# A change to a kernel

A Trainium2 kernel in Tile. Each change is traced through the code before it is run; then its result is given, and at the end why.

## The inputs

From the reference program:

~~~python
D_MODEL = 1024
BATCH = 1
SEQ = 1024
DEPTH = 1
ATT_HEADS = 8
ATT_KV_HEADS = 2
ATT_HEAD_DIM = 64
ATT_GROUP = ATT_HEADS // ATT_KV_HEADS
ATT_Q_DIM = ATT_HEADS * ATT_HEAD_DIM
ATT_KV_DIM = ATT_KV_HEADS * ATT_HEAD_DIM
WINDOW = 128
ATT_BLOCK = 128
ROPE_DIM = ATT_HEAD_DIM // 4
ROPE_THETA = 500000.0
GLA_HEADS = 4
GLA_KEY_DIM = D_MODEL // 2
GLA_VAL_DIM = D_MODEL
GLA_DK = GLA_KEY_DIM // GLA_HEADS
GLA_DV = GLA_VAL_DIM // GLA_HEADS
GLA_GATE_RANK = 16
GLA_GATE_NORM = 16.0
GLA_CHUNK = 64
N_EXPERTS = 16
EXPERT_FF = D_MODEL
CAPACITY_FACTOR = 2
PLE_DIM = 256
EPS = 1e-6
IN_SIZES = (ATT_Q_DIM, ATT_KV_DIM, ATT_KV_DIM,
            GLA_KEY_DIM, GLA_KEY_DIM, GLA_VAL_DIM, GLA_VAL_DIM,
            GLA_GATE_RANK, GLA_GATE_RANK, D_MODEL, D_MODEL)
IN_DIM = ATT_Q_DIM + 2 * ATT_KV_DIM + 2 * GLA_KEY_DIM + 2 * GLA_VAL_DIM + 2 * GLA_GATE_RANK + 2 * D_MODEL
kernel_name = "hybrid_swa_gla_ecmoe_block"
_drawn_inputs = setup_inputs
def setup_inputs(seed: int = 0) -> dict:
    key = jax.random.key(seed)
    ks = jax.random.split(key, 32)
    f32 = jnp.float32
    L, D = DEPTH, D_MODEL
    def w(k, shape, fan_in):
        return jax.random.normal(k, shape, f32) * (fan_in ** -0.5)
    def gain(k, shape):
        return 1.0 + 0.1 * jax.random.normal(k, shape, f32)
    x = jax.random.normal(ks[0], (BATCH, SEQ, D), f32)
    p = jax.random.normal(ks[1], (L, BATCH, SEQ, PLE_DIM), f32)
    offsets = jax.random.randint(ks[2], (BATCH, 1), 0, 1024, dtype=jnp.int32)
    positions = jnp.arange(SEQ, dtype=jnp.int32)[None, :] + offsets
    return {
        "x": x,
        "p": p,
        "positions": positions,
        "norm_mix": gain(ks[3], (L, D)),
        "w_in": w(ks[4], (L, D, IN_DIM), D),
        "gla_gate_up_fwd": w(ks[5], (L, GLA_GATE_RANK, GLA_KEY_DIM), GLA_GATE_RANK),
        "gla_gate_bias_fwd": 1.0 + 0.5 * jax.random.normal(ks[6], (L, GLA_KEY_DIM), f32),
        "gla_gate_up_bwd": w(ks[7], (L, GLA_GATE_RANK, GLA_KEY_DIM), GLA_GATE_RANK),
        "gla_gate_bias_bwd": 1.0 + 0.5 * jax.random.normal(ks[8], (L, GLA_KEY_DIM), f32),
        "attn_sink": 0.5 * jax.random.normal(ks[9], (L, ATT_HEADS), f32),
        "gla_norm": gain(ks[10], (L, GLA_VAL_DIM)),
        "w_branch_attn": w(ks[11], (L, ATT_Q_DIM, D), ATT_Q_DIM),
        "w_branch_gla": w(ks[12], (L, GLA_VAL_DIM, D), GLA_VAL_DIM),
        "w_out": w(ks[13], (L, D, D), D),
        "norm_ffn": gain(ks[14], (L, D)),
        "w_router": w(ks[15], (L, D, N_EXPERTS), D),
        "w_exp_gate": w(ks[16], (L, N_EXPERTS, D, EXPERT_FF), D),
        "w_exp_up": w(ks[17], (L, N_EXPERTS, D, EXPERT_FF), D),
        "w_exp_down": w(ks[18], (L, N_EXPERTS, EXPERT_FF, D), EXPERT_FF),
        "norm_ple": gain(ks[19], (L, D)),
        "w_ple_gate": w(ks[20], (L, D, D), D),
        "w_ple": w(ks[21], (L, PLE_DIM, D), PLE_DIM),
        "norm_final": gain(ks[22], (D,)),
    }
def setup_inputs(seed=0):
    import zlib
    import numpy as np
    out = dict(_drawn_inputs(seed))
    spreads = {}
    factors = {'attn_sink': 8.0, 'norm_ple': 3.221}
    for name, (base, spread) in spreads.items():
        noise = np.random.default_rng([zlib.crc32(name.encode()), seed]).standard_normal(out[name].shape)
        drawn = base * np.exp(spread * noise) if base else spread * noise
        out[name] = __import__('jax').numpy.asarray(drawn.astype(out[name].dtype))
    for name, factor in factors.items():
        out[name] = (out[name] * factor).astype(out[name].dtype)
    return out
~~~

## The kernel

This version passes the check below. Parts that the changes do not touch are left out, as marked.

~~~python
import math
from contextlib import ExitStack
import concourse.bass as bass
import concourse.tile as tile
from concourse import mybir
from concourse._compat import with_exitstack
F32 = mybir.dt.float32
F32R = mybir.dt.float32r
BF16 = mybir.dt.bfloat16
I32 = mybir.dt.int32
U8 = mybir.dt.uint8
AF = mybir.ActivationFunctionType
ALU = mybir.AluOpType
PSUM = bass.MemoryType.PSUM
DRAM = bass.MemoryType.DRAM
X = mybir.AxisListType.X
T = 1024
NT = 8
D = 1024
KC = 8
EPS = 1e-6
NE = 16
INV_FREQ = [float(500000.0 ** (-i / 8.0)) for i in range(8)]
C_QA, C_KA, C_QG, C_KG, C_VG, C_RG, C_Z, C_GA, C_GG = 0, 512, 768, 1280, 1792, 2816, 3840, 3872, 4896
# ... lines 25 to 31 left out
):
# ... lines 33 to 37 left out
    norm_ple, w_pg, w_ple = norm_ple[0], w_pg[0], w_ple[0]
    out = out[0]
    def pool(name, bufs=1, side=None, space=None):
        kw = {}
        if side:
            kw["side"] = side
        if space is not None:
            kw["space"] = space
        if space != DRAM:
            kw["reuse_waits"] = "tile"
        return tc.tile_pool(name=name, bufs=bufs, **kw)
    def dump(name, ap):
        if dbg is not None and name in dbg:
            nc.sync.dma_start(dbg[name], ap)
    const = ctx.enter_context(pool("const"))
    small = ctx.enter_context(pool("small", bufs=3))
    dram = ctx.enter_context(pool("dram", space=DRAM))
    ps = ctx.enter_context(pool("ps", bufs=2, space=PSUM))
    wraw = ctx.enter_context(pool("wraw", bufs=2))
    BUFS = {"mm": 2, "tr": 2, "a": 2, "b": 2}
    def bank(tag="mm"):
        return ps.tile([128, 512], F32, tag=tag, name="ps_" + tag, bufs=BUFS[tag])
    def bcast_row(ap1d, n):
        return bass.AP(tensor=ap1d.tensor, offset=ap1d.offset, ap=[[0, 128], [1, n]])
    def split(hi, lo, src, eng=nc.vector):
        return nc.scalar.copy(hi, src), eng.tensor_sub(lo, src, hi)
    def mm3(out_ps, sh, sl, mh, ml, start, stop):
        nc.tensor.matmul(out_ps, sh, mh, start=start, stop=False)
        nc.tensor.matmul(out_ps, sh, ml, start=False, stop=False)
        nc.tensor.matmul(out_ps, sl, mh, start=False, stop=stop)
    def rstd_of(ssum, n, n_col=1, sp=None):
        sp = sp or small
        eng = nc.vector
        shape = [128, n_col]
        v = sp.tile(shape, F32, name=f"rs_v{n_col}")
        eng.tensor_scalar(v, ssum, 1.0 / n, EPS, op0=ALU.mult, op1=ALU.add)
        y = sp.tile(shape, F32, name=f"rs_y{n_col}")
        t = sp.tile(shape, F32, name=f"rs_t{n_col}")
        eng.tensor_scalar(t.bitcast(I32), v.bitcast(I32), 1, None, op0=ALU.logical_shift_right)
# ... lines 77 to 89 left out
    ident = const.tile([128, 128], F32, name="ident")
# ... lines 91 to 93 left out
    warm = const.tile([128, 1], F32, name="warm")
    nc.vector.memset(warm, 0.0)
    nc.scalar.activation(warm, warm, AF.Sin)
    zero = const.tile([128, 512], BF16, name="zero")
    nc.vector.memset(zero, 0.0)
    def keep_warm(n, cols):
        for _ in range(n):
            nc.tensor.matmul(bank("b")[:, 0:cols], zero[:, 0:128], zero[:, 0:cols], start=True, stop=True)
# ... lines 102 to 104 left out
    aT_h = aT_pool.tile([128, KC, T], F32R, name="aT_h")
    aT_l = aT_pool.tile([128, KC, T], F32R, name="aT_l")
    sT = ExitStack()
    tmpc = sT.enter_context(pool("tmpc"))
    gst = tmpc.tile([32, 128], F32, name="gst")
# ... lines 110 to 114 left out
    posi = tmpc.tile([8, 128], I32, name="posi")
    nc.scalar.dma_start(posi, positions.rearrange("(c p) -> c p", p=128))
    sinkb = const.tile([128, 8], F32, name="sinkb")
    nc.scalar.dma_start(sinkb, bcast_row(sink, 8))
    posf = tmpc.tile([8, 128], F32, name="posf")
# ... lines 120 to 123 left out
    cols = const.tile([128, 40], F32, name="cols")
    nc.vector.tensor_copy(cols, pt[:, 0:40])
    gnorm, nfcol, plcol, posc = cols[:, 0:8], cols[:, 16:24], cols[:, 24:32], cols[:, 32:40]
    cosT = const.tile([128, 8, 8], F32, name="cosT")
    sinT = const.tile([128, 8, 8], F32, name="sinT")
    jp = tmpc.tile([128, 128], I32, name="jp")
    nc.gpsimd.iota(jp, pattern=[[1, 128]], base=0, channel_multiplier=-1)
    bmask = const.tile([128, 128], U8, name="bmask")
    nc.vector.tensor_scalar(bmask, jp, 0.0, None, op0=ALU.is_lt)
    tri = const.tile([128, 128], BF16, name="tri")
    nc.vector.tensor_scalar(tri, jp, 0.0, None, op0=ALU.is_ge)
    ones = const.tile([128, 128], BF16, name="ones")
    nc.gpsimd.memset(ones, 1.0)
    iot = const.tile([128, 128], BF16, name="iot")
    nc.gpsimd.iota(iot, pattern=[[1, 128]], base=1, channel_multiplier=0, allow_small_or_imprecise_dtypes=True)
    tok = const.tile([128, NT, 2], BF16, name="tok")
    nc.gpsimd.iota(tok[:, :, 0], pattern=[[128, NT]], base=0, channel_multiplier=0, allow_small_or_imprecise_dtypes=True)
    nc.gpsimd.iota(tok[:, :, 1], pattern=[[0, NT]], base=0, channel_multiplier=1, allow_small_or_imprecise_dtypes=True)
    posT = const.tile([128, NT, NE], BF16, name="posT")
    sT.close()
    whl = ctx.enter_context(pool("whl", bufs=4))
    def piece(loads, kc=KC, n=256, hl=None, cuts=1, eng=nc.vector):
        raw = wraw.tile([128, kc, n], F32, tag="raw", name="raw")
        h, l = [(hl or whl).tile([128, kc, n], F32R, tag=x if hl else "hi", name=x) for x in ("wh", "wl")]
        for i in range(cuts):
            ks = slice(i * kc // cuts, (i + 1) * kc // cuts)
            for c0, ap in loads:
                nc.sync.dma_start(raw[:, ks, c0:c0 + ap.shape[1]], ap.rearrange("(c p) n -> p c n", p=128)[:, ks])
        for i in range(cuts):
            ks = slice(i * kc // cuts, (i + 1) * kc // cuts)
            split(h[:, ks], l[:, ks], raw[:, ks], eng)
        return h, l
    def proj_tok(ps_ap, w, t, c0, n):
        tt = slice(t * 128, (t + 1) * 128)
        for k in range(KC):
            mm3(ps_ap, aT_h[:, k, tt], aT_l[:, k, tt], w[0][:, k, c0:c0 + n], w[1][:, k, c0:c0 + n],
                k == 0, k == KC - 1)
    def proj_T(ps_ap, w, half, c0, src=None, nk=KC):
        sh, sl = src or (aT_h, aT_l)
        tt = slice(half * 512, half * 512 + 512)
        for k in range(nk):
            mm3(ps_ap, w[0][:, k, c0:c0 + 128], w[1][:, k, c0:c0 + 128], sh[:, k, tt], sl[:, k, tt],
                k == 0, k == nk - 1)
    sZ = ExitStack()
    zp = sZ.enter_context(pool("zp"))
    em = zp.tile([128, 4, 2, 8], F32, name="em")
    sg_d = dram.tile([2, D, T], F32, name="sg_d")
    m1_d = dram.tile([D, T], F32, name="m1_d")
    oT_d = dram.tile([D, T], F32, name="oT_d")
    b_d = dram.tile([4, 4, 128, 512], F32, name="b_d")
    def gate_piece(g, q):
        base = (C_GA, C_GG)[g]
        return piece([(0, w_in[:, base + q * 256: base + (q + 1) * 256])])
# ... lines 177 to 194 left out
    new_sg = lambda: gp.tile([128, 2, 512], F32, tag="sgr", name="sgr", bufs=2)
    kT_h = atA.tile([128, 2, T], F32R, name="kT_h", bufs=1)
    kT_l = atA.tile([128, T], F32R, name="kT_l", bufs=1)
    va = atA.tile([128, NT, 128], F32, name="va", bufs=1)
    identb = atA.tile([128, 128], BF16, name="identb", bufs=1)
    nc.vector.tensor_copy(identb, ident)
    amask = atA.tile([128, 2, 128], BF16, name="amask", bufs=1)
# ... lines 202 to 206 left out
    nsink = atA.tile([128, 8], F32, name="nsink", bufs=1)
    nc.vector.tensor_scalar(nsink, sinkb, -1.0, None, op0=ALU.mult)
    def rope(dst, t, nh, pre):
        v = dst.rearrange("p (h d) -> p h d", d=64)
        t1, t2 = v[:, :, 0:8], v[:, :, 8:16]
        cs = cosT[:, t].unsqueeze(1).to_broadcast([128, nh, 8])
        sn = sinT[:, t].unsqueeze(1).to_broadcast([128, nh, 8])
        tm = [atA.tile([128, nh, 8], F32, name=f"{pre}{i}", bufs=1) for i in range(4)]
        nc.vector.tensor_tensor(tm[0], t1, cs, op=ALU.mult)
        nc.vector.tensor_tensor(tm[1], t2, sn, op=ALU.mult)
        nc.vector.tensor_tensor(tm[2], t2, cs, op=ALU.mult)
        nc.vector.tensor_tensor(tm[3], t1, sn, op=ALU.mult)
        nc.vector.tensor_sub(t1, tm[0], tm[1])
        nc.vector.tensor_add(t2, tm[2], tm[3])
    def kv_tile(t):
        pq = bank("mm")
        proj_tok(pq[:, 0:256], w_kv, t, 0, 256)
        nc.vector.tensor_copy(va[:, t], pq[:, 128:256])
        kt = atA.tile([128, 128], F32, name="kt", bufs=1)
        nc.scalar.copy(kt, pq[:, 0:128])
        rope(kt, t, 2, "rk")
        return kt
    def k_turned(t, kt):
        pt = bank("a")
        tt = slice(t * 128, (t + 1) * 128)
        nc.tensor.transpose(pt[:, 0:128], kt, ident)
        for g in range(2):
            r, o = [slice(i * 64, i * 64 + 64) for i in (g, 1 - g)]
            nc.scalar.copy(kT_h[r, g, tt], pt[r, 0:128])
            nc.gpsimd.tensor_copy(kT_h[o, g, tt], kT_h[r, g, tt])
            nc.vector.tensor_sub(kT_l[r, tt], pt[r, 0:128], kT_h[r, g, tt])
    qts, qT, w_q = [], {}, []
    def q_proj(t):
        qt = qtp.tile([128, 512], F32, name="qt")
        pq = bank("b")
        for g in range(2):
            proj_tok(pq[:, g * 256:(g + 1) * 256], w_q[g], t, 0, 256)
        nc.scalar.copy(qt.rearrange("p (c g d) -> p g c d", g=2, d=64),
                       pq.rearrange("p (g c d) -> p g c d", g=2, d=64))
        rope(qt, t, 8, "rq")
        qts.append(qt)
    with pool("wqp") as wqp, pool("pro", bufs=2) as pro, pool("pro1") as pro1:
        nmix = gp.tile([128, D], F32, tag="sgr", name="nmix", bufs=2)
        ss = pro1.tile([128, NT], F32, name="ssx")
        xts = []
        def load_x(t):
            xt = pro.tile([128, D], F32, name="xt", bufs=4)
            nc.sync.dma_start(xt, x[t * 128:(t + 1) * 128])
            xts.append(xt)
# ... lines 256 to 264 left out
        def norm_tile(t):
            if t + 4 < NT:
                load_x(t + 4)
            if t in (0, 1, 2, 4, 6):
                grp = range(t, t + (2 if t > 1 else 1))
                for u in grp:
                    junk = pro.tile([128, D], F32, name="a")
# ... lines 272 to 275 left out
            a = pro.tile([128, D], F32, name="a")
# ... lines 277 to 284 left out
        def rotary():
            invf = pro1.tile([128, 8], F32, name="invf")
            for i in range(8):
                nc.vector.memset(invf[:, i:i + 1], INV_FREQ[i])
            ang = pro1.tile([128, 8, 8], F32, name="ang")
            nrd = pro1.tile([128, 8, 8], F32, name="nrd")
            nc.vector.tensor_tensor(ang, posc.unsqueeze(2).to_broadcast([128, 8, 8]),
                                    invf.unsqueeze(1).to_broadcast([128, 8, 8]), op=ALU.mult)
            MAGIC = 12582912.0
# ... lines 294 to 316 left out
    zT = zu.tile([128, T], F32R, name="zT")
    U = zu.tile([128, 2, 512], F32R, name="U")
    def z_proj():
        with pool("zw") as zw:
            wz = zw.tile([128, KC, 128], F32, name="wz")
# ... lines 322 to 325 left out
            wz_h = zw.tile([128, KC, 128], F32R, name="wz_h")
            wz_l = zw.tile([128, KC, 128], F32R, name="wz_l")
# ... lines 328 to 335 left out
            U0 = zw.tile([128, 2, 512], F32, name="U0")
# ... lines 337 to 343 left out
            ul = zw.tile([128, 2, 512], F32, name="ul")
            nc.vector.tensor_sub(ul, U0, U)
            pidx = zw.tile([128, 1], I32, name="pidx")
            nc.gpsimd.iota(pidx, pattern=[[0, 1]], base=0, channel_multiplier=1)
            lowm = zw.tile([128, 1], F32, name="lowm")
            nc.vector.tensor_scalar(lowm, pidx, 97.0, None, op0=ALU.is_equal)
            him = zw.tile([128, 1], F32, name="him")
# ... lines 351 to 357 left out
    with pool("lp") as lp:
        one = lp.tile([128, 128], F32, name="one")
        nc.gpsimd.memset(one, 1.0)
        for h in range(4):
            if h in (1, 3):
                gate_proj(0, h // 2 + 1, new_sg)
            lt = lp.tile([128, 4, 512], F32, name="lt", bufs=2)
            lm = lp.tile([128, 4, 512], F32, name="lm", bufs=2)
# ... lines 366 to 374 left out
            mid = small.tile([128, 4, 2, 2], F32, name="mid")
# ... lines 376 to 392 left out
    def q_tile(t):
        pt = bank("tr")
        for c in range(4):
            nc.tensor.transpose(pt[:, c * 128:(c + 1) * 128], qts[t][:, c * 128:(c + 1) * 128], ident)
        qhl = ap2.tile([128, 2, 4, 128], F32R, name="qT")
        pt = pt.rearrange("p (c t) -> p c t", c=4)
        for g in range(2):
            r, o = [slice(i * 64, i * 64 + 64) for i in (g, 1 - g)]
            nc.scalar.copy(qhl[r, g], pt[r])
            nc.vector.tensor_sub(qhl[o, g], pt[r], qhl[r, g])
        qT[t] = qhl
    atT = {}
    def attn_block(b):
        lo_b, hi_b = max(0, b - 1), min(NT - 1, b + 1)
        nk = hi_b - lo_b + 1
        if b % 4 == 0:
            atT[b // 4] = (ap2.tile([128, 4, 512], F32R, name="atT_h", bufs=1),
                           ap2.tile([128, 4, 512], F32R, name="atT_l", bufs=1))
# ... lines 411 to 415 left out
        for cp in range(2):
            cs = slice(2 * cp, 2 * cp + 2)
            sm = [[ap2.tile([128, 384], F32, name="sm", bufs=6) for _ in range(2)] for _ in range(2)]
            nmx = small.tile([128, 2, 2], F32, name="nmx")
            den = small.tile([128, 2, 2], F32, name="den")
# ... lines 421 to 439 left out
            es = small.tile([128, 2, 2], F32, name="es")
            nc.vector.tensor_add(es, sinks[0][:, :, cs], nmx)
            nc.scalar.activation(es, es, AF.Exp)
            rd = small.tile([128, 2, 2], F32, name="rd")
# ... lines 444 to 450 left out
            for j in range(nk):
# ... lines 452 to 456 left out
                pT = ap2.tile([128, 512], F32, name="PT", bufs=3)
# ... lines 458 to 464 left out
    def m1_half(half, q):
        wba_v = w_ba.rearrange("(g c d) n -> g d c n", g=2, d=64)
        hs = slice(half * 512, half * 512 + 512)
        raw = wraw.tile([128, 4, 512], F32, tag="raw", name="raw")
        for g in range(2):
            nc.sync.dma_start(raw[g * 64:(g + 1) * 64], wba_v[g][:, :, q * 512:(q + 1) * 512])
        wh, wl = [whl.tile([128, 4, 512], F32R, tag="hi", name=x) for x in ("wh", "wl")]
        split(wh, wl, raw)
        for c2 in range(2):
            sg = gp.tile([128, 2, 512], F32, tag="sgr", name="sgr", bufs=2)
            rows = slice(q * 512 + c2 * 256, q * 512 + c2 * 256 + 256)
            nc.sync.dma_start(sg, sg_d[0, rows, hs].rearrange("(c p) t -> p c t", p=128))
            for c in range(2):
                pm = bank("mm")
                proj_T(pm, (wh, wl), 0, (c2 * 2 + c) * 128, src=atT[half], nk=4)
                nc.vector.scalar_tensor_tensor(sg[:, c], sg[:, c], 1.0, pm, op0=ALU.add, op1=ALU.mult)
            nc.gpsimd.dma_start(m1_d[rows, hs].rearrange("(c p) t -> p c t", p=128), sg)
    fill = {2: [lambda: gate_proj(0, 3, new_sg)], 3: [lambda: gate_proj(1, 0, new_sg)], 4: [lambda: gate_proj(1, 1, new_sg)], 5: [lambda: m1_half(0, 0)], 6: [lambda: m1_half(0, 1)]}
    q_tile(0)
# ... lines 484 to 493 left out
    sB.close()
    sC = ExitStack()
    g1 = sC.enter_context(pool("g1"))
    g2 = sC.enter_context(pool("g2"))
    gnh = g2.tile([128, 8], F32, name="gnh")
    nc.vector.tensor_scalar(gnh, gnorm, 0.5, None, op0=ALU.mult)
    def gla_head(h):
        hc = slice(h * 128, (h + 1) * 128)
        w_v = piece([(0, w_in[:, C_VG + h * 256:C_VG + (h + 1) * 256])])
        v_h = g2.tile([128, NT, 256], F32R, name="v_h")
        v_l = g1.tile([128, NT, 256], F32R, name="v_l")
        for u in range(4):
# ... lines 506 to 508 left out
            tt = slice(2 * (3 - u), 2 * (3 - u) + 2)
            split(v_h[:, tt], v_l[:, tt], pv)
        w_qk = piece([(0, w_in[:, C_QG + h * 128:C_QG + (h + 1) * 128]),
                      (128, w_in[:, C_KG + h * 128:C_KG + (h + 1) * 128])])
        egm = g2.tile([128, 2, 8], F32, name="egm", bufs=2)
        Q = {}
        def half_qk(half):
            qr = g1.tile([128, 512], F32, name="qr")
            kr = g1.tile([128, 512], F32, name="kr")
            pq = bank()
            proj_T(pq, w_qk, half, 0)
            nc.scalar.mul(qr, pq, 128.0 ** -0.5)
            pk = bank()
            proj_T(pk, w_qk, half, 128)
            nc.scalar.copy(kr, pk)
            return qr, kr
        def quarter(u, qr, kr):
            ls = slice((u % 2) * 256, (u % 2) * 256 + 256)
            b = g1.tile([128, 512], F32, name="b", bufs=2)
            nc.sync.dma_start(b, b_d[h, u])
            ep = g1.tile([128, 2, 256], F32, name="ep", bufs=2)
            en = g1.tile([128, 2, 256], F32, name="en", bufs=2)
# ... lines 531 to 539 left out
            qf = (g2.tile([128, 256], F32R, name="qf_h", bufs=4), g2.tile([128, 256], F32R, name="qf_l", bufs=4))
            qb = (g1.tile([128, 256], F32R, name="qb_h", bufs=2), g1.tile([128, 256], F32R, name="qb_l", bufs=2))
            split(qf[0], qf[1], ep[:, 0])
            split(qb[0], qb[1], ep[:, 1])
            pt = bank("tr")
            for i in range(4):
                nc.tensor.transpose(pt[:, i * 128:(i + 1) * 128],
                                    en.rearrange("p d l -> p (d l)")[:, i * 128:(i + 1) * 128], ident)
            ktk = (g1.tile([128, 2, 2, 128], F32R, name="ktk_h", bufs=2),
                   g1.tile([128, 2, 2, 128], F32R, name="ktk_l", bufs=2))
            pt4 = pt.rearrange("p (d c l) -> p d c l", d=2, c=2)
            split(ktk[0], ktk[1], pt4)
            Q[u] = (qf, qb, ep, en, ktk)
        kvf = g2.tile([128, 7, 256], F32, name="kvf")
        oa = g2.tile([128, NT, 256], F32, name="oa")
        def state(prev, f, kv):
            w = g2.tile([128, 256], F32, name="st", bufs=2)
            if prev is None:
                nc.vector.tensor_copy(w, kv)
            else:
                nc.vector.scalar_tensor_tensor(w, prev[0], prev[1], kv, op0=ALU.mult, op1=ALU.add)
            sh = g2.tile([128, 256], F32R, name="sh", bufs=2)
            sl = g2.tile([128, 256], F32R, name="sl", bufs=2)
            nc.scalar.mul(sh, w, f)
            nc.vector.scalar_tensor_tensor(sl, w, f, sh.bitcast(F32), op0=ALU.mult, op1=ALU.subtract)
            return (w, f), (sh, sl)
        st, sp = None, None
        hq = {}
        def ensure(u):
            if u in Q:
                return
            if u // 2 not in hq:
                hq[u // 2] = half_qk(u // 2)
            quarter(u, *hq[u // 2])
        AM = {}
        def intra(u):
# ... lines 576 to 582 left out
            am = g2.tile([128, 2, 128], F32, name="am")
# ... lines 584 to 586 left out
            amh = g1.tile([128, 2, 128], F32R, name="amh")
            aml = g1.tile([128, 2, 128], F32R, name="aml")
            split(amh, aml, am)
            AM[u] = amh, aml
        intra(3)
        for u in (3, 2, 1, 0):
            qf, qb, _, _, ktk = Q[u]
            amh, aml = AM[u]
            po = bank("b").rearrange("p (a n) -> p a n", a=2)
            for j in (1, 0):
                n = 2 * u + j
# ... lines 598 to 600 left out
                if n > 0:
                    mm3(pk[:, 1], ktk[0][:, 1, j], ktk[1][:, 1, j], v_h[:, n], v_l[:, n], True, True)
                    ensure((n - 1) // 2)
                    f = small.tile([128, 1], F32, name="fb")
                    nc.vector.tensor_mul(f, egm[:, 1, n:n + 1], em[:, h, 1, n - 1:n])
                    st, sp = state(st, f, pk[:, 1])
                if n < 7:
                    mm3(pk[:, 0], ktk[0][:, 0, j], ktk[1][:, 0, j], v_h[:, n], v_l[:, n], True, True)
                    nc.scalar.copy(kvf[:, n], pk[:, 0])
                if j == 0 and u:
                    intra(u - 1)
                mm3(po[:, j], amh[:, j], aml[:, j], v_h[:, n], v_l[:, n], True, old is None)
                if old is not None:
                    mm3(po[:, j], qb[0][:, ls], qb[1][:, ls], old[0], old[1], False, True)
            nc.scalar.copy(oa[:, 2 * u:2 * u + 2], po)
        w_r = piece([(0, w_in[:, C_RG + h * 256:C_RG + (h + 1) * 256])])
        w_g = gate_piece(1, 3) if h == 3 else None
        st, sp = None, None
        for n in range(1, 8):
            f = small.tile([128, 1], F32, name="ff")
            nc.vector.tensor_mul(f, egm[:, 0, n - 1:n], em[:, h, 0, n:n + 1])
            st, sp = state(st, f, kvf[:, n - 1])
            po = bank("b")
            qf = Q[n // 2][0]
            ls = slice((n % 2) * 128, (n % 2) * 128 + 128)
            mm3(po[:, 0:256], qf[0][:, ls], qf[1][:, ls], sp[0], sp[1], True, True)
            nc.vector.tensor_add(oa[:, n], po[:, 0:256], oa[:, n])
        rT = g2.tile([128, 2, T], F32, name="rT")
        for c in range(2):
            for half in range(2):
                pr = bank()
                proj_T(pr, w_r, half, c * 128)
                th = g2.tile([128, 512], F32, name="th")
# ... lines 634 to 636 left out
        dst = rT if h < 3 else wraw.tile([128, 2, T], F32, tag="raw", name="raw")
        ss = small.tile([128, NT], F32, name="ss8")
        for n in range(NT):
            jk = g2.tile([128, 256], F32, tag="am", name="jk")
# ... lines 641 to 653 left out
        if h < 3:
            nc.gpsimd.dma_start(oT_d[h * 256:(h + 1) * 256].rearrange("(c p) t -> p c t", p=128), rT)
        return dst, w_g
    for h in range(4):
        oT_last, w_g = gla_head(h)
    sC.close()
    sZ.close()
    rawX = ctx.enter_context(pool("rawX", bufs=2))
    rawA = ctx.enter_context(pool("rawA", bufs=4))
    rawB = ctx.enter_context(pool("rawB", bufs=2))
    rawE = ctx.enter_context(pool("rawE", bufs=2))
    def slot(p, shape, dt=F32):
        return p.tile([128, *shape], dt, tag="hi" if p is whl else "raw", name="slot")
    def parts(raw, shape, pools, eng=nc.vector):
        hi, lo = [slot(p, shape, F32R) for p in pools]
        nc.scalar.copy(hi, raw)
        if eng is None:
            nc.vector.tensor_sub(lo[:, 0:2], raw[:, 0:2], hi[:, 0:2])
            nc.gpsimd.tensor_sub(lo[:, 2:4], raw[:, 2:4], hi[:, 2:4])
        else:
            eng.tensor_sub(lo, raw, hi)
        return hi, lo
    last_load = [None]
    def loaded(p, shape, ap, queue=nc.sync):
        raw = slot(p, shape)
        last_load[0] = queue.dma_start(raw, ap.rearrange("(c p) n -> p c n", p=128)).ins
        return raw
    def mpiece(w, k0, c0, rawp, pools, eng=nc.vector, gain=None, queue=nc.sync):
        raw = loaded(rawp, (4, 512), w[k0 * 128:(k0 + 4) * 128, c0:c0 + 512], queue)
        if gain is None:
            return parts(raw, (4, 512), pools, eng)
        hi, lo = [slot(p, (4, 512), F32R) for p in pools]
        for k in range(4):
            g = gain[:, k0 + k:k0 + k + 1]
            nc.scalar.mul(hi[:, k], raw[:, k], g)
            nc.vector.scalar_tensor_tensor(lo[:, k], raw[:, k], g, hi[:, k].bitcast(F32), op0=ALU.mult, op1=ALU.subtract)
        return hi, lo
    LL, AA = (whl, whl), (rawA, rawA)
    def bg_load(q, p):
        return loaded(p, (KC, 256), w_bg[:, q * 256:(q + 1) * 256])
    bg = [parts(bg_load(0, rawX), (KC, 256), LL)]
    oT = []
    for h, rp in enumerate((rawX, wraw, rawX)):
        oT.append(parts(loaded(rp, (2, T), oT_d[h * 256:(h + 1) * 256]), (2, T), AA if h < 2 else (rawB, rawB)))
    after_oT = last_load[0]
    oT.append(parts(oT_last, (2, T), (rawE, rawE)))
    with pool("sgp", bufs=2, side="right") as sgp:
        gate_proj(1, 3, lambda: [sgp.tile([128, 512], F32, name="sgh") for _ in range(2)], w_g)
    sA.close()
    rawC = ctx.enter_context(pool("rawC", bufs=4, side="right"))
    sM = ExitStack()
    mg = sM.enter_context(pool("mg", bufs=2, side="right"))
    mT = [slot(rawC, (KC, 256)) for _ in range(4)]
    for q in range(4):
        if q + 1 < 4:
            bg.append(parts(bg_load(q + 1, wraw if q == 0 else rawX), (KC, 256), LL))
        wh, wl = bg[q]
        rows = slice(q * 256, q * 256 + 256)
        sg2, m12, pms = [], [], {}
        for half in range(2):
            hs = slice(half * 512, half * 512 + 512)
            sg = mg.tile([128, 2, 512], F32, name="sg2")
            m1 = mg.tile([128, 2, 512], F32, name="m1r")
            with tc.issue_after(after_oT):
                nc.sync.dma_start(sg, sg_d[1, rows, hs].rearrange("(c p) t -> p c t", p=128))
                nc.sync.dma_start(m1, m1_d[rows, hs].rearrange("(c p) t -> p c t", p=128))
            sg2.append(sg)
            m12.append(m1)
        groups = [(half, c) for half in range(2) for c in range(2)]
        if q == 0:
            order = [(k, g) for k in range(KC) for g in groups]
        else:
            order = [(k, (half, c)) for half in range(2) for k in range(KC) for c in range(2)]
        for k, (half, c) in order:
            if k == 0:
                pms[half, c] = bank("b" if half else "mm")
            hs = slice(half * 512, half * 512 + 512)
            cs = slice(c * 128, c * 128 + 128)
            mm3(pms[half, c], wh[:, k, cs], wl[:, k, cs], oT[k // 2][0][:, k % 2, hs], oT[k // 2][1][:, k % 2, hs],
                k == 0, k == KC - 1)
            if k == KC - 1:
                sg = sg2[half][:, c]
                nc.vector.scalar_tensor_tensor(sg, sg, 1.0, pms[half, c], op0=ALU.add, op1=ALU.mult)
                for i in range(2):
                    ts = slice(i * 256, i * 256 + 256)
                    nc.vector.tensor_add(mT[2 * half + i][:, 2 * q + c], sg[:, ts], m12[half][:, c, ts])
    wo = {(0, 0): mpiece(w_out, 0, 0, wraw, LL)}
    for k, c, pl in ((1, 0, AA), (0, 1, AA), (1, 1, LL)):
        wo[k, c] = mpiece(w_out, 4 * k, 512 * c, wraw if c else rawX, pl)
    sM.close()
    TW = D + NE + 1
    h_d = dram.tile([T, D], F32, name="h_d")
    xn_d = dram.tile([T, TW], F32, name="xn_d")
    pw_d = dram.tile([512, D], F32, name="pw_d")
    so1 = ExitStack()
    o1 = so1.enter_context(pool("o1", side="right"))
    sO = ExitStack()
    o2 = sO.enter_context(pool("o2", bufs=2, side="right"))
    nffn = o2.tile([128, D], F32, name="nffn", bufs=1)
    nc.sync.dma_start(nffn, bcast_row(norm_ffn, D))
    wr = o1.tile([128, KC, 32], F32, name="wr")
    nc.vector.memset(wr, 0.0)
    nc.sync.dma_start(wr[:, :, 0:NE], w_router.rearrange("(c p) e -> p c e", p=128))
    affA = o1.tile([128, NT, NE], F32, name="affA")
    for k in range(KC):
        nc.vector.tensor_scalar(wr[:, k], wr[:, k], nfcol[:, k:k + 1], None, op0=ALU.mult)
    grp = {0: (0, 2), 2: (2, 4), 4: (4, 6), 6: (6, 7), 7: (7, 8)}
    cand = {g: o1.tile([NE, (b - a) * 128], F32, name=f"cand{g}") for g, (a, b) in grp.items()}
    place = {t: cand[g][:, (t - a) * 128:(t - a + 1) * 128] for g, (a, b) in grp.items() for t in range(a, b)}
    top = [o1.tile([NE, 128], F32, name=f"top{i}") for i in range(2)]
    srt = o1.tile([NE, 128], F32, name="srt")
    hs2 = o1.tile([NE, 128], F32, name="hs2")
    def top128(src, dst, n):
        for r in range(min(n, 128) // 8):
            m8 = dst[:, 8 * r:8 * r + 8]
            nc.vector.max(m8, src[:, 0:n])
            if r < min(n, 128) // 8 - 1:
                nc.vector.match_replace(out=src[:, 0:n], in_to_replace=m8, in_values=src[:, 0:n], imm_value=-1.0)
    def larger(dst, a, b):
        nc.vector.tensor_tensor(dst, a, b[:, ::-1], op=ALU.max)
    def merge(b):
        larger(top[1], top[0], b)
        assert ordered([top[1], top[0]], 64) == 1
    def ordered(b, s):
        cur = 0
        while s:
            v = b[cur].rearrange("p (g a s) -> p g a s", a=2, s=s)
            w = b[1 - cur].rearrange("p (g a s) -> p g a s", a=2, s=s)
            nc.vector.tensor_tensor(w[:, :, 0], v[:, :, 0], v[:, :, 1], op=ALU.max)
            nc.vector.tensor_tensor(w[:, :, 1], v[:, :, 0], v[:, :, 1], op=ALU.min)
            cur = 1 - cur
            s //= 2
        return cur
    def sorted2(dst, src):
        a, b = src[:, 0:64], src[:, 64:128][:, ::-1]
        nc.vector.tensor_tensor(dst[:, 0:64], a, b, op=ALU.max)
        nc.vector.tensor_tensor(dst[:, 64:128], a, b, op=ALU.min)
        assert ordered([dst, src], 32) == 0
    def msplit(t):
        hl = slot(rawB, (2, KC, 128), F32R)
        split(hl[:, 0], hl[:, 1], mT[t // 2][:, :, t % 2 * 128:t % 2 * 128 + 128], nc.gpsimd if t else nc.vector)
        return hl
    def p_load(pool_, t0):
        raw = slot(pool_, (2, 4, 256))[:, 0]
        nc.sync.dma_start(raw, p[t0 * 128:(t0 + 4) * 128].rearrange("(c p) n -> p c n", p=128))
        return raw
    def p_turned(raw, pT):
        for g in range(2):
            pt = bank("tr")
            for c in range(4):
                nc.tensor.transpose(pt[:, c * 128:(c + 1) * 128],
                                    raw[:, 2 * g + c // 2, c % 2 * 128:c % 2 * 128 + 128], ident)
            sl = slice(2 * g, 2 * g + 2)
            split(pT[:, 0, sl], pT[:, 1, sl], pt.rearrange("p (t c k) -> p t c k", t=2, c=2))
    def p_product(pw, pT, wp, i):
        for c in range(2):
            cc = slice(c * 512, c * 512 + 512)
            po = bank("b")
            for k in range(2):
                mm3(po, pT[:, 0, i, k], pT[:, 1, i, k], wp[0][:, k, cc], wp[1][:, k, cc], k == 0, k == 1)
            nc.scalar.mul(pw[:, i % 2, cc], po, 0.5)
    for t in range(NT):
        tt = slice(t * 128, (t + 1) * 128)
        ht = o2.tile([128, D], F32, name="ht")
        nc.sync.dma_start(ht, x[tt])
        if t == 0:
            hl = {0: msplit(0)}
        if t + 1 < NT:
            hl[t + 1] = msplit(t + 1)
        mh, ml = hl[t][:, 0], hl[t][:, 1]
        for c in range(2):
            po = bank("mm")
            for k in range(KC):
                w = wo[k // 4, c]
                mm3(po, mh[:, k], ml[:, k], w[0][:, k % 4], w[1][:, k % 4], k == 0, k == KC - 1)
            cc = slice(c * 512, c * 512 + 512)
            nc.vector.scalar_tensor_tensor(ht[:, cc], po, 0.5, ht[:, cc], op0=ALU.mult, op1=ALU.add)
        nc.gpsimd.dma_start(h_d[tt], ht)
        xa = o2.tile([128, TW], F32, name="xa", bufs=1)
        ss = small.tile([128, 1], F32, name="ss")
        junk = o2.tile([128, D], BF16, name="junk", bufs=1)
        sq = nc.scalar.activation(junk, ht, AF.Square, accum_out=ss).ins
        rs = rstd_of(ss, D)
        hT = o2.tile([128, KC, 128], F32, name="hT", bufs=1)
# ... lines 838 to 843 left out
        pl = bank("a")
        for k in range(KC):
            g = slice(k % 4 * 32, k % 4 * 32 + 32)
            nc.tensor.matmul(pl[g, 0:128], wr[:, k], hT[:, k], start=k < 4, stop=k >= 4)
        lg4 = o2.tile([128, 128], F32, name="lg4", bufs=1)
# ... lines 849 to 851 left out
        lg = small.tile([128, NE], F32, name="lg")
        nc.vector.tensor_reduce(lg, pa[:, 0:128].rearrange("p (g e) -> p e g", g=4)[:, 0:NE], axis=X, op=ALU.add)
        nmx = small.tile([128, 1], F32, name="nmx1")
# ... lines 855 to 857 left out
        den = small.tile([128, 1], F32, name="den1")
        nc.scalar.activation(aff, lg, AF.Exp, bias=nmx, scale=rs, accum_out=den)
        rd = small.tile([128, 1], F32, name="rd1")
# ... lines 861 to 863 left out
        nc.tensor.transpose(pa[0:NE, 0:128], aff, ident)
        placed = nc.scalar.copy(place[t], pa[0:NE, 0:128]).ins
        nc.gpsimd.tensor_mul(xa[:, 0:D], ht, nffn)
        nc.gpsimd.tensor_copy(xa[:, D:D + NE], aff)
        nc.gpsimd.tensor_copy(xa[:, D + NE:TW], rs)
        nc.gpsimd.dma_start(xn_d[tt], xa)
        if t == 2:
            p_raw = p_load(rawX, 0)
            with tc.issue_after(sq):
                wp = parts(loaded(rawX, (2, D), w_ple), (2, D), (rawC, rawC), nc.gpsimd)
        if t == 5:
            pT = slot(rawC, (2, 4, 2, 128), F32R)
            with tc.issue_after(sq):
                p_turned(p_raw, pT)
        if t == 2:
# ... lines 879 to 888 left out
    sO.close()
    eg = ctx.enter_context(pool("eg", bufs=2))
    gtl = o1.tile([NE, 2, 128], F32, name="gtl")
    cg = o1.tile([NE, 2], F32, name="cg")
# ... lines 893 to 899 left out
    thr = o1.tile([128, 2, NE], F32, name="thr")
    nc.vector.tensor_copy(thr, pt[:, 0:2 * NE].rearrange("p (i e) -> p i e", i=2))
    msk = o1.tile([128, 2, NT, NE], BF16, name="msk")
# ... lines 903 to 908 left out
    for t in range(NT - 1):
        n = NT - 1 - t
        for a in range(2):
            nc.tensor.matmul(prv[:, a, t + 1:NT], ones, msk[:, a, t:t + 1].to_broadcast([128, n, NE]),
                             start=False, stop=t == NT - 2 and a == 1)
    pr = pr[:, 0:256].rearrange("p (a t e) -> p a t e", a=2, t=NT)
    sl0 = o1.tile([128, NT, NE], F32, name="sl0")
    sl1 = o1.tile([128, NT, NE], F32, name="sl1")
    nc.vector.tensor_tensor(sl0, pr[:, 0], msk[:, 0], op=ALU.mult)
    nc.vector.tensor_tensor(sl1, pr[:, 1], thr[:, 1:2].to_broadcast([128, NT, NE]), op=ALU.add)
    nc.vector.tensor_tensor(sl1, sl1, msk[:, 1], op=ALU.mult)
    placing = nc.vector.tensor_tensor(posT, sl0, sl1, op=ALU.add).ins
    st = {}
    def tokens(e):
        oh = eg.tile([128, NT, 128], BF16, name="oh", bufs=1)
        nc.vector.tensor_tensor(oh, posT[:, :, e:e + 1].to_broadcast([128, NT, 128]),
                                iot.unsqueeze(1).to_broadcast([128, NT, 128]), op=ALU.is_equal)
        pi = bank("a")
        for t in range(NT):
            nc.tensor.matmul(pi[:, 0:2], oh[:, t], tok[:, t], start=t == 0, stop=t == NT - 1)
        idx = eg.tile([128, 1], I32, name="idx", bufs=NE)
        ins = nc.vector.tensor_scalar(idx, pi[:, 0:1], pi[:, 1:2], None, op0=ALU.add).ins
        st[e] = dict(idx=idx)
        return ins
    def gather(e):
        xg = st[e]["xg"] = eg.tile([128, TW], F32, name="xg", bufs=1)
        return nc.gpsimd.indirect_dma_start(
            out=xg, out_offset=None, in_=xn_d[:, :],
            in_offset=bass.IndirectOffsetOnAxis(ap=st[e]["idx"][:, 0:1], axis=0)).ins
    for e in range(2):
        found = tokens(e)
        gathered = gather(e)
    tokens(2)
    for i in range(4):
        if i % 2 == 0:
            pw = slot(rawX, (2, D))
        p_product(pw, pT, wp, i)
        if i % 2:
            nc.scalar.dma_start(pw_d[(i - 1) * 128:(i + 1) * 128].rearrange("(c p) n -> p c n", p=128), pw)
    so1.close()
    sE = ExitStack()
    e2 = sE.enter_context(pool("e2", side="right"))
    rawD = ctx.enter_context(pool("rawD"))
    cycle = [wraw] * 2 + [rawE] * 2 + [rawB] * 2 + [rawC] * 4 + [rawD]
    pairs = [LL, LL, AA, AA, (rawX, rawX)]
    first_pairs = pairs[:4] * 2
    n_pieces = [0]
    def next_pool():
        n_pieces[0] += 1
        return cycle[(n_pieces[0] - 1) % len(cycle)]
    def next_parts():
        n = n_pieces[0] - 1
        return first_pairs[n] if n < len(first_pairs) else pairs[(n + 1) % len(pairs)]
    def transposed(src, th, tl, g):
        pt = bank("tr")
        for c in range(4):
            nc.tensor.transpose(pt[:, c * 128:(c + 1) * 128],
                                src[:, (g * 4 + c) * 128:(g * 4 + c + 1) * 128], ident)
        split(th[:, g * 4:g * 4 + 4], tl[:, g * 4:g * 4 + 4], pt.rearrange("p (c t) -> p c t", c=4))
    def part(po, src, w, k2, c):
        n = n_pieces[0]
        eng = nc.gpsimd if n < 3 else None if n % 6 == 3 else nc.vector
        with ExitStack() as es:
            if n < 5:
                for ins in (found, placed):
                    es.enter_context(tc.issue_after(ins))
            if 6 <= n < 10:
                es.enter_context(tc.issue_after(gathered))
            wh, wl = mpiece(w, 4 * k2, 512 * c, next_pool(), next_parts(), eng, queue=nc.gpsimd if 6 <= n < 10 else nc.sync)
        for k in range(4):
            kk = 4 * k2 + k
            mm3(po, src[0][:, kk], src[1][:, kk], wh[:, k], wl[:, k], kk == 0, kk == KC - 1)
    def hl_pair(po, name, **kw):
        return [po.tile([128, KC, 128], F32R, name=name + x, **kw) for x in ("_h", "_l")]
    def begin(e, after=None):
        st[e]["xt"] = hl_pair(e2, "xt")
        col = st[e]["col"] = eg.tile([128, NE + 1], F32, name="col", bufs=NE)
        with tc.issue_after(after) if after else ExitStack():
            nc.scalar.copy(col, st[e]["xg"][:, D:TW])
        for g in range(2):
            transposed(st[e]["xg"], *st[e]["xt"], g)
    with tc.issue_after(placing):
        keep_warm(60, 256)
    begin(0)
    for e in range(NE):
        s = st[e]
        hid = e2.tile([128, D], F32, tag="hid", name="hid", bufs=2)
        hT = hl_pair(e2, "hT")
        for c in range(2):
            cc = slice(c * 512, c * 512 + 512)
            pg = bank("mm")
            for k2 in range(2):
                part(pg, s["xt"], w_eg[e], k2, c)
            silu = nc.scalar.activation(hid[:, cc], pg, AF.Silu, scale=s["col"][:, NE:NE + 1])
            pu = bank("mm")
            for k2 in range(2):
                part(pu, s["xt"], w_eu[e], k2, c)
            nc.vector.scalar_tensor_tensor(hid[:, cc], pu, s["col"][:, NE:NE + 1], hid[:, cc], op0=ALU.mult, op1=ALU.mult)
            transposed(hid, *hT, c)
        pd = [bank("b"), bank("b")]
        for c in range(2):
            part(pd[c], hT, w_ed[e], 0, c)
            if c == 0 and e + 1 < NE:
                begin(e + 1, silu.ins)
        if e + 2 < NE:
            gather(e + 2)
        if e + 3 < NE:
            tokens(e + 3)
        y = e2.tile([128, D], F32, tag="hid", name="y", bufs=2)
        for c in range(2):
            part(pd[c], hT, w_ed[e], 1, c)
            nc.scalar.mul(y[:, c * 512:c * 512 + 512], pd[c], s["col"][:, e:e + 1])
        nc.gpsimd.indirect_dma_start(out=h_d[:, :], in_=y, in_offset=None, compute_op=ALU.add,
                                     out_offset=bass.IndirectOffsetOnAxis(ap=s["idx"][:, 0:1], axis=0))
    def next_slot(shape, dt=F32):
        return slot(next_pool(), shape, dt)
    p_raw = p_load(next_pool(), 4)
    wp = parts(loaded(next_pool(), (2, D), w_ple), (2, D), next_parts())
    pT = next_slot((2, 4, 2, 128), F32R)
    p_turned(p_raw, pT)
    wg = {(k, 0): mpiece(w_pg, 4 * k, 0, next_pool(), next_parts(), gain=plcol) for k in range(2)}
    pws = {}
    for i in range(4):
        if i % 2 == 0:
            pw = next_slot((2, D))
        p_product(pw, pT, wp, i)
        pws[4 + i] = pw[:, i % 2]
    sE.close()
    f2 = ctx.enter_context(pool("f2", bufs=2, side="right"))
    hs_ = {}
    def rows(src, t, n=2):
        r = next_pool().tile([128, 2, D], F32, tag="raw", name="raw")
        return r, nc.sync.dma_start(r[:, 0:n], src[t * 128:(t + n) * 128].rearrange("(c p) n -> p c n", p=128)).ins
    def keep(d, t, n, r):
        d.update({t + i: r[:, i] for i in range(n)})
    r, first = rows(h_d, 0, 1)
    keep(hs_, 0, 1, r)
    with tc.issue_after(first):
        wg.update({(k, 1): mpiece(w_pg, 4 * k, 512, next_pool(), next_parts(), gain=plcol) for k in range(2)})
        keep(hs_, 1, 2, rows(h_d, 1)[0])
        keep(pws, 0, 2, rows(pw_d, 0)[0])
        nfin = next_pool().tile([128, 2, D], F32, tag="raw", name="raw")[:, 0]
        nc.sync.dma_start(nfin, bcast_row(norm_final, D))
        for t in (2, 4, 6):
            keep(hs_, t + 1, 2 if t < 6 else 1, rows(h_d, t + 1, 2 if t < 6 else 1)[0])
            if t == 2:
                keep(pws, t, 2, rows(pw_d, t)[0])
    F = {}
    def front(t):
        ht = hs_[t]
        nT = hl_pair(f2, "nT")
        for g in range(2):
            transposed(ht, *nT, g)
        junk = f2.tile([128, D], BF16, name="junk", bufs=1)
        ss = small.tile([128, 1], F32, name="ssf")
        nc.scalar.activation(junk, ht, AF.Square, accum_out=ss)
        rs = rstd_of(ss, D)
        rh = small.tile([128, 1], F32, name="rsh", bufs=4)
        nc.vector.tensor_scalar(rh, rs, 0.5, None, op0=ALU.mult)
        F[t] = ht, nT, rh
    def ple(t):
        tt = slice(t * 128, (t + 1) * 128)
        ht, nT, rh = F[t]
        pw = pws[t]
        last = t == NT - 1
        groups = [(0, 512), (512, 256), (768, 256)] if last else [(0, 512), (512, 512)]
        ss = small.tile([128, 3], F32, name="ss3")
        for i, (c0, n) in enumerate(groups):
            po = bank("mm")
            for k in range(KC):
                w = wg[k // 4, c0 // 512]
                ws = slice(c0 % 512, c0 % 512 + n)
                mm3(po[:, 0:n], nT[0][:, k], nT[1][:, k], w[0][:, k % 4, ws], w[1][:, k % 4, ws], k == 0, k == KC - 1)
            cc = slice(c0, c0 + n)
            sg = f2.tile([128, 512], F32, name="sg3")[:, 0:n]
            nc.scalar.activation(sg, po[:, 0:n], AF.Tanh, scale=rh)
            nc.vector.scalar_tensor_tensor(sg, sg, 1.0, pw[:, cc], op0=ALU.add, op1=ALU.mult)
            nc.vector.tensor_add(ht[:, cc], ht[:, cc], sg)
            nc.scalar.activation(sg, ht[:, cc], AF.Square, accum_out=ss[:, i:i + 1])
        sm = small.tile([128, 1], F32, name="ssm")
        nc.vector.tensor_reduce(sm, ss[:, 0:len(groups)], axis=X, op=ALU.add)
        rs = rstd_of(sm, D)
        for c in range(2):
            cc = slice(c * 512, c * 512 + 512)
            nc.vector.scalar_tensor_tensor(ht[:, cc], ht[:, cc], rs, nfin[:, cc], op0=ALU.mult, op1=ALU.mult)
            (nc.sync if last else nc.gpsimd).dma_start(out[tt, cc], ht[:, cc])
    front(0)
    front(1)
# ... lines 1097 to 1100 left out
_INS = ['x', 'p', 'positions', 'norm_mix', 'w_in', 'gla_gate_up_fwd', 'gla_gate_bias_fwd',
        'gla_gate_up_bwd', 'gla_gate_bias_bwd', 'attn_sink', 'gla_norm', 'w_branch_attn',
        'w_branch_gla', 'w_out', 'norm_ffn', 'w_router', 'w_exp_gate', 'w_exp_up', 'w_exp_down',
        'norm_ple', 'w_ple_gate', 'w_ple', 'norm_final']
_OUTS = [((1, 1024, 1024), 'float32')]
def kernel(**inputs):
    import numpy as _np
    import concourse.bacc as _bacc
    import concourse.tile as _tile
    from concourse import mybir as _mybir
    from concourse.bass_utils import run_bass_kernel_spmd as _run
    nc = _bacc.Bacc("TRN2", target_bir_lowering=False, num_devices=1)
    arrays, args = {}, []
    for name in _INS:
        a = _np.ascontiguousarray(inputs[name])
        arrays[f"in_{name}_dram"] = a
        args.append(nc.dram_tensor(f"in_{name}_dram", a.shape, _mybir.dt.from_np(a.dtype), kind="ExternalInput").ap())
    for i, (shape, dtype) in enumerate(_OUTS):
        dt = _mybir.dt.from_np(_np.dtype(dtype))
        args.append(nc.dram_tensor(f"out_{i}_dram", shape, dt, kind="ExternalOutput").ap())
    with _tile.TileContext(nc) as tc:
        tile_hybrid_block(tc, *args)
    r = _run(nc, [arrays], core_ids=[0])
    got = tuple(r.results[0][f"out_{i}_dram"] for i in range(len(_OUTS)))
    return got[0]
~~~

## The check

Each version is built for the chip and then run in the instruction-level simulator with its race detector on. The run must end, and the outputs must be finite and agree with the reference within bounds. A version can fail by a data race, a semaphore race, a deadlock, NaN or inf, wrong values, a read of memory that it has not written, or a refusal by the build. The simulator fills memory that was never written with NaN and refuses most reads of bytes that still belong to an earlier tile. Tile gives a tile its slot at its first write; tiles of one tag take their slots in the order in which the code first writes them, while other ready work may be reordered; a deadlock over slots is found when the kernel is built. The race detector takes semaphore waits and drains, with what follows from them, as order. Queue order serves between TensorE's matmuls and transposes, except in the row-tile case below; on another engine it does not order a compute instruction's write after an earlier compute instruction's read, whatever the distance. It also counts as data races, when nothing orders them, two engines on one PSUM bank and 32-partition quadrant, reads included; two matmuls from different row tiles of one tiling mode into one bank and quadrant; and two Pool instructions in which different Q7 cores both read or both write the same 16 partitions, the cores being counted from each operand's start partition. A wait on an engine's compute instruction covers its earlier compute instructions. Most reads of SBUF or PSUM bytes last written under another tensor's name are refused, padding included.

## Change 1, to the kernel above

~~~diff
--- before.py
+++ after.py
@@ -744,7 +744,6 @@
     TW = D + NE + 1
     h_d = dram.tile([T, D], F32, name="h_d")
     xn_d = dram.tile([T, TW], F32, name="xn_d")
-    pw_d = dram.tile([512, D], F32, name="pw_d")
     so1 = ExitStack()
     o1 = so1.enter_context(pool("o1", side="right"))
     sO = ExitStack()
@@ -939,26 +938,21 @@
         found = tokens(e)
         gathered = gather(e)
     tokens(2)
+    pws = {}
     for i in range(4):
         if i % 2 == 0:
             pw = slot(rawX, (2, D))
         p_product(pw, pT, wp, i)
-        if i % 2:
-            nc.scalar.dma_start(pw_d[(i - 1) * 128:(i + 1) * 128].rearrange("(c p) n -> p c n", p=128), pw)
+        pws[i] = pw[:, i % 2]
     so1.close()
     sE = ExitStack()
     e2 = sE.enter_context(pool("e2", side="right"))
     rawD = ctx.enter_context(pool("rawD"))
-    cycle = [wraw] * 2 + [rawE] * 2 + [rawB] * 2 + [rawC] * 4 + [rawD]
-    pairs = [LL, LL, AA, AA, (rawX, rawX)]
-    first_pairs = pairs[:4] * 2
+    cycle = [wraw] * 2 + [rawE] * 2 + [rawB] * 2 + [rawA] * 4 + [rawD] + [rawC] * 4
     n_pieces = [0]
     def next_pool():
         n_pieces[0] += 1
         return cycle[(n_pieces[0] - 1) % len(cycle)]
-    def next_parts():
-        n = n_pieces[0] - 1
-        return first_pairs[n] if n < len(first_pairs) else pairs[(n + 1) % len(pairs)]
     def transposed(src, th, tl, g):
         pt = bank("tr")
         for c in range(4):
@@ -967,17 +961,19 @@
         split(th[:, g * 4:g * 4 + 4], tl[:, g * 4:g * 4 + 4], pt.rearrange("p (c t) -> p c t", c=4))
     def part(po, src, w, k2, c):
         n = n_pieces[0]
-        eng = nc.gpsimd if n < 3 else None if n % 6 == 3 else nc.vector
-        with ExitStack() as es:
-            if n < 5:
-                for ins in (found, placed):
-                    es.enter_context(tc.issue_after(ins))
-            if 6 <= n < 10:
-                es.enter_context(tc.issue_after(gathered))
-            wh, wl = mpiece(w, 4 * k2, 512 * c, next_pool(), next_parts(), eng, queue=nc.gpsimd if 6 <= n < 10 else nc.sync)
-        for k in range(4):
-            kk = 4 * k2 + k
-            mm3(po, src[0][:, kk], src[1][:, kk], wh[:, k], wl[:, k], kk == 0, kk == KC - 1)
+        rows = slice(k2 * 512, k2 * 512 + 512)
+        with tc.issue_after(gathered) if 11 <= n < 17 else ExitStack():
+            raw = loaded(next_pool(), (4, 512), w[rows, c * 512:c * 512 + 512], nc.gpsimd if 11 <= n < 17 else nc.sync)
+        for j in range(2):
+            hl = slot(whl, (2, 2, 512), F32R)
+            with ExitStack() as es:
+                if n < 3:
+                    for ins in (found, placed):
+                        es.enter_context(tc.issue_after(ins))
+                split(hl[:, 0], hl[:, 1], raw[:, 2 * j:2 * j + 2], nc.gpsimd if n < 2 or n % 6 == 3 and j else nc.vector)
+            for k in range(2):
+                kk = 4 * k2 + 2 * j + k
+                mm3(po, src[0][:, kk], src[1][:, kk], hl[:, 0, k], hl[:, 1, k], kk == 0, kk == KC - 1)
     def hl_pair(po, name, **kw):
         return [po.tile([128, KC, 128], F32R, name=name + x, **kw) for x in ("_h", "_l")]
     def begin(e, after=None):
@@ -1023,11 +1019,10 @@
     def next_slot(shape, dt=F32):
         return slot(next_pool(), shape, dt)
     p_raw = p_load(next_pool(), 4)
-    wp = parts(loaded(next_pool(), (2, D), w_ple), (2, D), next_parts())
+    wp = parts(loaded(next_pool(), (2, D), w_ple), (2, D), (next_pool(), next_pool()))
     pT = next_slot((2, 4, 2, 128), F32R)
     p_turned(p_raw, pT)
-    wg = {(k, 0): mpiece(w_pg, 4 * k, 0, next_pool(), next_parts(), gain=plcol) for k in range(2)}
-    pws = {}
+    wg = {(k, 0): mpiece(w_pg, 4 * k, 0, next_pool(), LL, gain=plcol) for k in range(2)}
     for i in range(4):
         if i % 2 == 0:
             pw = next_slot((2, D))
@@ -1044,15 +1039,12 @@
     r, first = rows(h_d, 0, 1)
     keep(hs_, 0, 1, r)
     with tc.issue_after(first):
-        wg.update({(k, 1): mpiece(w_pg, 4 * k, 512, next_pool(), next_parts(), gain=plcol) for k in range(2)})
+        wg.update({(k, 1): mpiece(w_pg, 4 * k, 512, next_pool(), AA, gain=plcol) for k in range(2)})
         keep(hs_, 1, 2, rows(h_d, 1)[0])
-        keep(pws, 0, 2, rows(pw_d, 0)[0])
         nfin = next_pool().tile([128, 2, D], F32, tag="raw", name="raw")[:, 0]
         nc.sync.dma_start(nfin, bcast_row(norm_final, D))
         for t in (2, 4, 6):
             keep(hs_, t + 1, 2 if t < 6 else 1, rows(h_d, t + 1, 2 if t < 6 else 1)[0])
-            if t == 2:
-                keep(pws, t, 2, rows(pw_d, t)[0])
     F = {}
     def front(t):
         ht = hs_[t]
~~~

### Trace

1. The diff, hunk by hunk.
 - Hunk 1 drops the DRAM tile `pw_d`.
 - Hunk 2 keeps the first four `p_product` results in two `rawX` slots through `pws[i]`. It drops the scalar-queue stores, makes `cycle` 15 entries long with `[rawA] * 4` in it, and drops `pairs`, `first_pairs` and `next_parts`.
 - Hunk 3 rewrites `part`: one raw load, then two half pieces, each one `whl` slot of shape (2, 2, 512) holding hi and lo. The Pool load queue moves to 11 <= n < 17, and the `issue_after` conditions change.
 - Hunk 4 takes the tail's `wp` hi and lo from `next_pool()` twice and puts `wg[k, 0]` in `LL`. The later `pws = {}` goes.
 - Hunk 5 puts `wg[k, 1]` in `AA` and removes the two reads of `pw_d`.

2. Hunk 1. Does any reader of `pw_d` remain? Its store was in hunk 2 and its reads, `rows(pw_d, 0)` and `rows(pw_d, t)`, were in hunk 5. All are gone, so no name dangles.

3. Hunk 2, `rawX`. It has `bufs=2`. `p_raw` and the raw `w_ple` load use it at t == 2; both are read out by `p_turned` and `parts`. The `pw` tiles at i = 0 and i = 2 then take the two slots, and `ple(0)` to `ple(3)` read them. Does anything later ask `rawX` for a slot? The new `cycle` has no `rawX`, and the new pairs are `LL` and `AA`. The two slots can stay occupied to the end. Each half is fully written: `nc.scalar.mul(pw[:, i % 2, cc], po, 0.5)` covers i % 2 in {0, 1} and cc over both 512 halves. `pws` is not cleared later, since its second definition was removed, so `pws[4 + i]` adds to it.

4. Hunk 3, the first trips of `part`. n = 0, 1 load into `wraw`, 2, 3 into `rawE`, 4, 5 into `rawB`, 6 to 9 into `rawA`, 10 into `rawD`, 11 to 14 into `rawC`. Does `rawC` come free? It holds `wp` hi and lo and `pT`, which the four early `p_product` calls read; those precede the experts in code and wait on none of their pieces. n = 11 to 16 issue from the Pool queue. n = 15 reuses a `wraw` slot whose Pool splits (n < 2) come earlier in code. No cycle shows there.

5. Hunk 3, the half pieces. `hl` is 2 x 2 x 512 x 4 = 8192 bytes per partition, the same as a (4, 512) F32R slot. `split(hl[:, 0], hl[:, 1], raw[:, 2 * j:2 * j + 2], ...)` has matching shapes [128, 2, 512]. For k2 = 0, j = 0, 1 and k = 0, 1, kk runs 0, 1, 2, 3; for k2 = 1 it runs 4 to 7. `start` falls on 0 and `stop` on 7, as one group per bank. The weight row kk matches `raw[:, 2j + k]`. Pool operands are all SBUF, which the Trainium skill's PSUM page requires. Each half releases its `whl` slot after its six matmuls, so four slots rotate freely.

6. Hunk 4 needs the cycle position. One expert calls `part` 4 times for the gate, 4 for up and 4 for down: 12. Sixteen experts give 192 calls, each with one `next_pool()`. 192 = 12 x 15 + 12, so the tail starts at index 12.
 - `p_raw`: index 12, `rawC`.
 - raw `w_ple`: 13, `rawC`; `wp` hi: 14, `rawC`; `wp` lo: 0, `wraw`.
 - `pT`: 1, `wraw`.
 - `wg[0, 0]` raw: 2, and `wg[1, 0]` raw: 3, both `rawE`; their hi and lo fill all four `whl` slots.
 - `pw` for i = 0 and 2: 4 and 5, `rawB`.
 The four `whl` slots are held to the end, and nothing later takes `whl`. This hunk closes.

7. Hunk 5 continues the count.
 - `rows(h_d, 0, 1)`: index 6, `rawA`. `keep(hs_, 0, 1, r)` makes it `hs_[0]`.
 - `wg[0, 1]` raw: index 7, `rawA`; hi and lo from `AA = (rawA, rawA)`.
 - `wg[1, 1]` raw: index 8, `rawA`; hi and lo again from `AA`.
 - `rows(h_d, 1)`: index 9, `rawA`.
 `rawA` is `pool("rawA", bufs=4)`. `slot` uses tag "raw" there, as does `rows`, so all eight tiles share four slots.

8. Can eight tiles pass through four slots? By first writes in code order: `hs_[0]` takes one, `wg[0, 1]` raw one, its hi and lo the other two. The raw is released once hi and lo are computed, and `wg[1, 1]` raw takes that slot. Live now: `hs_[0]`, hi and lo of `wg[0, 1]`, raw of `wg[1, 1]`. The next first write is `nc.scalar.mul(hi[:, k], raw[:, k], g)` for `wg[1, 1]`, and it needs a fifth slot.

9. Which of the four could be released?
 - The raw of `wg[1, 1]` is read by the very instructions that write the waiting hi and lo.
 - hi and lo of `wg[0, 1]` are read by `mm3` in every `ple(t)` through `w = wg[k // 4, c0 // 512]`.
 - `hs_[0]` is `ht` in `ple(0)`; it is updated in `nc.vector.tensor_add(ht[:, cc], ht[:, cc], sg)` for the columns from 512 on, then scaled and sent out. That add needs `po`, summed over k = 0 to 7, and k >= 4 reads `wg[1, 1]`.
 So each release waits, directly or through `ple`, on the hi that is waiting for the release.

10. Could another order of ready work avoid it? `ple(0)` needs `hs_[0]` and four `wg[., 1]` tiles live at once: five tiles in `rawA`, four slots. First writes of one tag keep code order, and even without that five do not fit in four. The left-out lines 1097 to 1100 cannot change this, since any `ple(0)` call has this need. Expert pieces in `rawA` are gone by then, and that frees no more than the four counted.

11. Remaining places: `nfin` takes index 10, `rawD`; the later `h_d` rows take 11, 12 and 13, `rawC`. There, `p_raw` and raw `w_ple` have been read out, and `wp` hi frees after the last `p_product`, so those rows are supplied.

12. Weighing: hunks 1 to 4 showed no fault. The `rawA` shortage in hunk 5 holds on every schedule and is a cycle over slots, found when the kernel is built, before any value is computed. The forecast is a deadlock on the first write of `wg[1, 1]`'s hi tile.

Verdict before the run: it deadlocks (chance of passing: 3 in 100).

### Result

The version deadlocked.

~~~text
DeadlockException: Deadlock detected!
Tile slot_14998 (needed by I-15000, InstActivation from kernel.py::688) is waiting for a slot of tag 'raw' of pool 'rawA' (bufs=4); all of that tag's slots are held by raw_14982, slot_14986, slot_14987, slot_14996.
If the tiles on a line above must be live at the same time, raise bufs= for their tag or give some of them another tag.
  line 1113, in kernel: with _tile.TileContext(nc) as tc:
~~~

## Trying a fix

Step 8 found it: slot_14998 is the hi of `wg[1, 1]`; the four `rawA` holders are raw_14982 (`hs_[0]`), slot_14986 and slot_14987 (hi and lo of `wg[0, 1]`) and slot_14996 (raw of `wg[1, 1]`). The second pair needs two slots elsewhere; `rawE` has them after its two raws.

~~~diff
--- before.py
+++ after.py
@@ -1040,5 +1040,5 @@
     keep(hs_, 0, 1, r)
     with tc.issue_after(first):
-        wg.update({(k, 1): mpiece(w_pg, 4 * k, 512, next_pool(), AA, gain=plcol) for k in range(2)})
+        wg.update({(k, 1): mpiece(w_pg, 4 * k, 512, next_pool(), (AA, (rawE, rawE))[k], gain=plcol) for k in range(2)})
         keep(hs_, 1, 2, rows(h_d, 1)[0])
         nfin = next_pool().tile([128, 2, D], F32, tag="raw", name="raw")[:, 0]
~~~

`rawA` ends with `hs_[0]`, the `wg[0, 1]` pair and the `h_d` rows from 1, which follow the raw of `wg[1, 1]`: four slots. `rawE` gives both slots once `wg[0, 0]` and `wg[1, 0]` are split, and no later index of `cycle` in the tail returns to it. All slots are 8192 bytes per partition, so space stays the same. The remaining risk is a fault in the expert pieces that the build's stop hid from the race detector. Chance of passing: 88 in 100.

The patched version passed the check.

The run confirms that the second pair fits in `rawE` and that the kernel passes; the patched version was not run on a chip. The patch cures the fault. It gives up `AA` for `wg[1, 1]` alone, whose hi and lo now wait for the raws of `wg[0, 0]` and `wg[1, 0]`. The risk named for the expert pieces did not show, though no run tested that hunk alone.

## Why change 1 failed

The rule that decides is the check's: a tile gets its slot at its first write, and tiles of one tag are first written in code order. A first write that finds every slot held by a tile whose last use waits on that write can never be placed.

In the kernel before the change `cycle` held no `rawA`, so neither raws nor `h_d` rows went there. In the tail `next_parts` sent only `wg[1, 0]` and `wg[1, 1]` to `AA`, four tiles for four slots.

On a chip. The build stops while the instructions are being ordered, so no program exists and nothing reaches a chip.

The trace in hindsight. The forecast was right, down to the tile whose first write stuck. Steps 7 to 9 decided it, and they hold. Step 10 set aside the left-out lines 1097 to 1100, and the result bears that out. The build stopped at this deadlock, so the clean findings on hunks 1 to 4 are borne out only as far as the pass of the patched version goes.

To carry over. When a change sends more tiles to a tag, list them in the order of their first writes; with a rotating list of pools, count the position from the total of earlier calls. At each first write that finds all `bufs` slots held, see whether some holder's last use can come without that write.
